# A change to a kernel

A Trainium2 kernel in raw Bass. Each change is traced through the code before it is run; then its result is given, and at the end why.

## The inputs

From the reference program:

~~~python
D_MODEL = 1024
BATCH = 1
SEQ = 256
DEPTH = 2
GRID_W = 64
CTX_LEN = 256
N_MIXERS = 4
EPS = 1e-6
ROPE_THETA = 10000.0
Q_BLOCK = 128
FNET_GROUPS = 8
FNET_GROUP_DIM = D_MODEL // FNET_GROUPS
DIFF_HEAD_DIM = 64
DIFF_HEADS = D_MODEL // (2 * DIFF_HEAD_DIM)
HGRN_EXPAND = 128
HGRN_HEADS = D_MODEL // HGRN_EXPAND
HGRN_HEAD_V = D_MODEL // HGRN_HEADS
HGRN_FORGET_DIM = HGRN_HEADS * HGRN_EXPAND
HGRN_CHUNK = 64
GQA_HEAD_DIM = 128
GQA_Q_HEADS = D_MODEL // GQA_HEAD_DIM
GQA_KV_HEADS = 2
GQA_GROUP = GQA_Q_HEADS // GQA_KV_HEADS
D_FF = -(-8 * D_MODEL // (3 * 256)) * 256
N_FNET_LAYERS = len(range(0, DEPTH, N_MIXERS))
N_DIFF_LAYERS = len(range(1, DEPTH, N_MIXERS))
N_HGRN_LAYERS = len(range(2, DEPTH, N_MIXERS))
N_GQA_LAYERS = len(range(3, DEPTH, N_MIXERS))
DEPTH_2 = 1
N_META = 16
MLA_HEADS = 8
MLA_NOPE = 128
MLA_ROPE = 64
MLA_V = 128
MLA_Q_RANK = 256
MLA_KV_RANK = 256
MLA_WIDTH = MLA_HEADS * MLA_V
ROPE_BASE = 10000.0
NA_HEADS = 16
NA_HEAD_DIM = 64
def setup_inputs(seed=0):
    out = dict(first_inputs(seed))
    for name, value in second_inputs(seed + 1).items():
        if name != "x":
            out[name + "_2"] = value
    return out
def setup_inputs(seed=0):
    import zlib
    import numpy as np
    out = dict(_drawn_inputs(seed))
    spreads = {}
    factors = {'fnet_b_out': 7.473,
     'diff_q_gain': 8.0,
     'diff_k_gain': 8.0,
     'diff_lambda': 2.975,
     'diff_subln_gain': 5.308,
     'norm_w_2': 5.962,
     'q_lat_norm_w_2': 8.0,
     'kv_lat_norm_w_2': 8.0,
     'mla_qn_w_2': 8.0,
     'mla_qpe_w_2': 8.0,
     'mla_kn_w_2': 8.0,
     'mla_kpe_w_2': 8.0,
     'na_q_norm_w_2': 8.0,
     'na_k_norm_w_2': 8.0,
     'na_meta_bias_2': 3.872}
    for name, (base, spread) in spreads.items():
        noise = np.random.default_rng([zlib.crc32(name.encode()), seed]).standard_normal(out[name].shape)
        drawn = base * np.exp(spread * noise) if base else spread * noise
        out[name] = jnp.asarray(drawn.astype(out[name].dtype))
    for name, factor in factors.items():
        out[name] = (out[name] * factor).astype(out[name].dtype)
    return out
~~~

## The kernel

This version passes the check below. Parts that the changes do not touch are left out, as marked.

~~~python
import math
from contextlib import ExitStack
import numpy as np
import concourse.bass as bass
from concourse import mybir
F32 = mybir.dt.float32
F32R = mybir.dt.float32r
ACT = mybir.ActivationFunctionType
ALU = mybir.AluOpType
AX_X = mybir.AxisListType.X
P = 128
D = 1024
KD = D // P
L = 256
# ... lines 15 to 24 left out
N_META = 16
L2 = L + N_META
MLA_HEADS, MLA_NOPE, MLA_ROPE, MLA_V, MLA_RANK = 8, 128, 64, 128, 256
NA_HEADS, NA_DIM, NA_WIN_R, NA_WIN_C = 16, 64, 8, 16
# ... lines 29 to 31 left out
SPLIT_SLOTS = 4
AHEAD = SPLIT_SLOTS
SLAB = 2048
HALF = SLAB // 2
# ... lines 36 to 38 left out
RUN = REL_C * (SLOTS_R - 1) + GRID_W
RUNS_AT = 6400
BIAS_W = N_META + SLOTS_R * GRID_W + N_META
def shape_tables():
    eye = np.eye(P)
    half = np.kron(np.eye(2), np.ones((64, 64)))
# ... lines 45 to 98 left out
    at, out = 0, {}
# ... lines 100 to 104 left out
G = slab_starts()
NAV_G = [G["mix"] + 2 * s for s in range(4)]
UQ_G = [G["mix"] + 1, G["mix"] + 3]
# ... lines 108 to 117 left out
    _group.update(first=len(ADA_SLABS), pairs_before=sum(x["n"] for x in ADA_GROUPS[:_g]))
    for _i, _slot in enumerate(_group["slots"]):
        ADA_SLABS.append(dict(group=_g, p=_i // 2, half=_i % 2, slot=_slot,
                              use=sum(x["slot"] == _slot for x in ADA_SLABS)))
# ... lines 122 to 127 left out
def build(nc, d, out):
    with ExitStack() as ctx:
# ... lines 130 to 133 left out
        ps = ctx.enter_context(nc.psum_tensor("ps", [P, 8, 512], F32))
# ... lines 135 to 137 left out
        HW = L2 + L
        hh = sb("hh", [P, KD, HW], F32R)
        hl = sb("hl", [P, KD, HW], F32R)
# ... lines 141 to 143 left out
        wh = sb("wh", [P, SPLIT_SLOTS, HALF], F32R)
        wl = sb("wl", [P, SPLIT_SLOTS, HALF], F32R)
        big = sb("big", [P, 13824])
        tab = sb("tab", [P, KEPT])
        ex = sb("ex", [P, 2, 2, 512])
        sq = sb("sq", [P, 2, HW])
        rstd = sb("rstd", [P, 2, HW])
        nrm = sb("nrm", [P, 2, HW])
        t1 = sb("t1", [P, L2])
# ... lines 153 to 164 left out
        gb = sb("gb", [P, KD, 2])
        cond = sb("cond", [P, 2 * KD])
        eps_c = sb("eps_c", [P, 1])
        sml = sb("sml", [P, 16])
        nm = sb("nm", [P, 3, 2])
# ... lines 170 to 175 stand in the diff
        for name in list(TABLE_COLS)[:N_KEPT]:
            T[name] = tab[:, at:at + TABLE_COLS[name]]
            at += TABLE_COLS[name]
        def view(at, n, pattern=None, **kw):
            v = big[:, at:at + n]
            return v.rearrange(pattern, **kw) if pattern else v
# ... lines 182 to 204 left out
        def ada_piece(buf):
            return ada_buf[buf // 2][:, buf % 2 * 1024:(buf % 2 + 1) * 1024].rearrange("p (k n) -> p k n", k=2)
        dq = view(0, 2048, "p (h n) -> p h n", h=8)
        dk = view(2048, 4096, "p (h n) -> p h n", h=8)
# ... lines 209 to 215 stand in the diff
        mg = view(9616, 2048, "p (h n) -> p h n", h=8)
        lat32 = ex[:].rearrange("p a b c -> p (a b c)")[:, 0:2 * HW].rearrange("p (k n) -> p k n", k=2)
        nq = view(0, 2048, "p (h n) -> p h n", h=8)
        nkx = view(2048, 8 * (L2 + N_META), "p (h n) -> p h n", h=8)
        ng = view(4352, 2048, "p (h n) -> p h n", h=8)
        runs = view(RUNS_AT, NA_HEADS * RUN, "p (h n) -> p h n", h=NA_HEADS)
        bias = view(RUNS_AT + NA_HEADS * RUN, 4 * BIAS_W, "p (s n) -> p s n", s=4)
        nv_real = view(11664, 2048, "p (t e) -> p t e", t=2)
        assert RUNS_AT + NA_HEADS * RUN + 4 * BIAS_W <= 11664
# ... lines 225 to 230 stand in the diff
            if at < 512:
                return tab[0:N_META, ROTARY_AT + at:ROTARY_AT + at + n]
            return x_ctx_flat[0:N_META, 6 * L + at - 512:6 * L + at - 512 + n]
        def par_of(name, k=0, n=1):
# ... lines 235 to 246 left out
        rounded = sem("half_rounded")
        split = sem("half_split")
# ... lines 249 to 263 left out
        v_ch = sem("dve_chain")
# ... lines 265 to 291 left out
        s_ucp = sem("unit_copied")
        s_urdy = sem("unit_ready")
        s_sc = sem("scores_done")
        s_mx = sem("row_max")
        s_ex = sem("exp_done")
        s_lam = sem("lambda_applied")
        s_w = sem("weights_ready")
        s_tr = sem("weights_turned")
        s_trc = sem("weights_copied")
        s_pv = sem("pv_done")
# ... lines 302 to 304 left out
        s_on = sem("o_scaled")
        s_or = sem("o_rounded")
        s_os = sem("o_split")
# ... lines 308 to 315 left out
        def positive(eng, s, value):
            if type(value) is int and value <= 0:
                return
            eng.wait_ge(s, value)
        def raw_half(at):
            g, half = divmod(at, 2)
            v = raw[:, g % RAW_SLOTS, :]
            if G["ffn0_out"] <= g < G["ffn0_out"] + 11 or G["ffn1_out"] <= g < G["ffn1_out"] + 11 \
                    or g >= G["out2"]:
                return v[:, half * D:(half + 1) * D], D, 1
            if g == G["kpe"]:
                return v[:, half * 256:(half + 1) * 256], 256, 1
# ... lines 328 to 333 stand in the diff
            return v.rearrange("p (k n) -> p k n", k=k) if k > 1 else v
# ... lines 335 to 345 stand in the diff
                         src.rearrange("(k p) n -> p k n", p=P)).then_inc(landed[at % RAW_SLOTS], 16)
        def tile_of(which, at, k, n):
            return which[:, at % SPLIT_SLOTS, 0:k * n].rearrange("p (k n) -> p k n", k=k)
        def product(o, w_hi, w_lo, m_hi, m_lo, first, last, **kw):
            nc.tensor.matmul(o, w_hi, m_hi, start=first, stop=False, **kw)
            nc.tensor.matmul(o, w_hi, m_lo, start=False, stop=False, **kw)
            return nc.tensor.matmul(o, w_lo, m_hi, start=False, stop=last, **kw)
# ... lines 353 to 368 left out
        NORMS = {
# ... lines 370 to 379 left out
        BASE, SPLIT_BASE, at = {}, {}, 0
# ... lines 381 to 432 left out
        def norm_dve(dve, name):
# ... lines 434 to 447 left out
            def shifted(k):
# ... lines 449 to 452 left out
                for _, off, w, _, shift in parts:
                    src = nrm[:, k % 2, at:at + w]
# ... lines 455 to 467 left out
        def squares_added(pool, name):
            n = sum(p[2] for p in NORMS[name][2])
            for k in range(1, N_ADDED):
# ... lines 471 to 476 left out
                nc.gpsimd.tensor_tensor(sq_acc[:, 0:n], first, sq[:, k % 2, 0:n], ALU.add).then_inc(s_added, 1)
# ... lines 478 to 483 left out
                    nc.tensor.matmul(ps[:, bank, 0:b - a], T["ones"], sq_acc[:, a:b], start=True, stop=False)\
# ... lines 485 to 488 left out
                ins = nc.tensor.matmul(ps[:, bank, 0:b - a], T["ones"], sq[:, k % 2, a:b], start=(k == 0),
                                       stop=(k == tiles - 1))
# ... lines 491 to 494 left out
        def unit(kind, q, k, col, cols, width, frees, **kw):
            return dict(kind=kind, q=q, k=k, col=col, cols=cols, w=width, frees=frees, **kw)
        def seg(dst, a, b):
            return (dst, a, b)
        DIFF_UNITS, LAT_UNITS, GATE_UNITS, MLA_UNITS, NA_GATE_UNITS, NA_UNITS = [], [], [], [], [], []
        for h in range(8):
            DIFF_UNITS.append(unit("head", 2 * G["diff_k"] + h, KD, 0, P, NT, 1,
                                   red="half", dim=64, gain="dk", rope=("cos_d", "sin_d", L),
                                   out=[seg(dk[:, h, L:NT], L, NT)], dst=dk[:, h, 0:L]))
        for h in range(8):
            DIFF_UNITS.append(unit("head", 2 * G["diff_q"] + h, KD, 0, P, L, 1,
                                   red="half", dim=64, gain="dq", rope=("cos_d", "sin_d", L), out=[],
                                   dst=dq[:, h, :]))
        for s in range(4):
# ... lines 509 to 533 stand in the diff
                         dst=nv_of(t, s * 256, 256)) for t in range(3)]
        na_v = [na_value_units(s) for s in range(4)]
        MLA_UNITS.append(na_v[0][0])
        for s in range(4):
# ... lines 538 to 546 stand in the diff
        for m in range(8):
            GATE_UNITS.append(unit("silu", 2 * G["gmla"] + m, KD, 0, P, L, 1, dst=mg[:, m, :]))
        for m in range(8):
            NA_UNITS.append(unit("head", 2 * G["naq"] + m, KD, 0, P, L, 1, red="half",
                                 dim=64, gain="naq", rope=None, out=[seg(nq[:, m, :], 0, L)]))
        for m in range(8):
            NA_UNITS.append(unit("head", 2 * G["nak"] + m, KD, 0, P, L2, 1, red="half",
                                 dim=64, gain="nak", rope=None,
# ... lines 555 to 577 left out
        def unit_out(u):
            bank = u["u"] % 3
            if u["kind"] == "token":
                return ps[0:u["w"], bank, 0:u["cols"]]
            return ps[0:u["cols"], bank, 0:u["w"]]
# ... lines 583 to 587 left out
        def unit_start(pe, u, first_of_half):
            if first_of_half:
                pe.wait_ge(split, u["q"] + 1)
            if u["u"] >= 3:
# ... lines 592 to 594 left out
                else:
                    pe.wait_ge(s_ucp, v["c"] + 1)
        def unit_tile(u, k):
            mh, ml = (ah, al) if "src" in u else (hh, hl)
# ... lines 599 to 601 left out
            first, last = k == 0, k == u["k"] - 1
            if u["kind"] == "token":
# ... lines 604 to 611 left out
                        return w[:, at:at + 2, k * P:(k + 1) * P]
                oo = o.rearrange("p (h e) -> p h e", h=2)
                nc.tensor.matmul(oo, mh[:, k, tok], cols(wh), start=first, stop=False)
                nc.tensor.matmul(oo, mh[:, k, tok], cols(wl), start=False, stop=False)
                ins = nc.tensor.matmul(oo, ml[:, k, tok], cols(wh), start=False, stop=last)
# ... lines 617 to 624 stand in the diff
                c = slice(u["col"], u["col"] + u["cols"])
                m = slice(off, off + u["w"])
                ins = product(o, whv[:, k, c], wlv[:, k, c], mh[:, k, m], ml[:, k, m], first, last)
            if last:
                if u["frees"]:
# ... lines 630 to 632 left out
        def units_pe(pe, phase, h_base=None, before=0):
            for i in range(len(phase) + 2):
# ... lines 635 to 652 left out
                if 2 <= i and phase[i - 2].get("rope"):
# ... lines 654 to 657 left out
                    nc.tensor.matmul(ps[0:m, 5 + u["r"] % 2, 0:w], T["rot"][0:m, 0:m],
                                     nrm[0:m, u["h"] % 2, 0:w], start=True, stop=True).then_inc(s_urot, 1)
# ... lines 660 to 666 left out
        def units_act(act, link, phase):
            for i in range(len(phase) + 1):
                if i < len(phase):
                    u = phase[i]
                    unit_done(act, u)
                    if u["kind"] == "head":
                        positive(act, s_usum, u["h"] - 1)
                        nc.scalar.activation(sq[0:u["cols"], u["h"] % 2, 0:u["w"]], unit_out(u),
# ... lines 675 to 681 stand in the diff
                    act.wait_ge(s_usum, u["h"] + 1)
                    positive(act, s_unrm, u["h"])
                    link(nc.scalar.activation(rstd[0:m, 1, 0:w], ps[0:m, 3 + u["h"] % 2, 0:w], ACT.Ln,
                                              bias=eps_c[0:m, 0:1], scale=1.0 / u["dim"]))
                    nc.scalar.activation(rstd[0:m, 0, 0:w], rstd[0:m, 1, 0:w], ACT.Exp,
                                         scale=-0.5).then_inc(s_urs, 1)
                for q in halves_after(phase, i):
                    round_next(act, q)
        def units_dve(dve, link, phase):
            for i in range(len(phase) + 2):
                if 1 <= i <= len(phase) and phase[i - 1]["kind"] == "head":
# ... lines 693 to 697 left out
                    if u["rope"]:
                        w = u["rope"][2]
                        old = [v for v in ROPED if v["h"] == u["h"] - 2]
                        if old:
                            dve.wait_ge(s_urdy, old[0]["r"] + 1)
# ... lines 703 to 708 left out
                if i >= 2 and phase[i - 2].get("rope"):
# ... lines 710 to 712 left out
                    dve.wait_ge(s_unrm, u["h"] + 1)
                    positive(dve, s_urdy, u["r"])
                    tile = nrm[0:m, u["h"] % 2, 0:w]
                    link(nc.vector.tensor_tensor(t1[0:m, 0:w], tile, T[cos][0:m, 0:w], ALU.mult))
# ... lines 717 to 723 stand in the diff
            if done:
                dve.wait_ge(s_urdy, done[-1]["r"] + 1)
        def chunk_plan(keys):
# ... lines 727 to 733 stand in the diff
        for name, a in ATT.items():
            a.update(name=name, steps=2 * a["heads"], s0=step_base, h0=head_base, g0=group_base, m0=map_base)
            a["groups"] = a["heads"] // a["pair"]
            step_base += a["steps"]
            head_base += a["heads"]
            group_base += a["groups"]
# ... lines 740 to 754 stand in the diff
            return ps[:, 6 + f % 2, 0:L]
        def att_pe(pe, a, tail=None):
            for i in range(a["steps"] + 6):
                if i < a["steps"]:
                    h, t = divmod(i, 2)
                    if i >= 2:
                        pe.wait_ge(s_ex, a["m0"] + (i - 1) * a["maps"])
                    for c in range(a["maps"]):
                        pairs = scores_of(a, h, t, c)
                        for j, (w, m) in enumerate(pairs):
                            ins = nc.tensor.matmul(ps[:, score_bank(a, i, c), 0:a["keys"]], w, m,
                                                   start=(j == 0), stop=(j == len(pairs) - 1))
                    ins.then_inc(s_sc, 1)
                if i % 2 == 1 and 0 <= (i - 5) // 2 < a["heads"]:
                    h = (i - 5) // 2
                    f = h // a["pair"]
                    pe.wait_ge(s_trc, a["s0"] + 2 * h + 2)
                    if h % a["pair"] == 0:
                        positive(pe, s_on, a["g0"] + f - 1)
                    part = P // a["pair"]
                    row = h % a["pair"] * part
                    plan = chunk_plan(a["keys"])
                    for j, (_, n) in enumerate(plan):
                        ins = nc.tensor.matmul(o_psum(a, f)[row:row + part, :], values_of(a, h, j, n),
                                               turned(a)[0:n, h % 2, j, :], start=(j == 0), stop=(j == len(plan) - 1))
                    ins.then_inc(s_pv, 1)
                if a["name"] == "diff" and i % 2 == 0 and 0 <= (i - 6) // 2 < a["heads"]:
                    sub_sum(pe, a, (i - 6) // 2)
                if 2 <= i < a["steps"] + 2:
                    j0 = i - 2
                    pe.wait_ge(s_w, a["s0"] + j0 + 1)
                    positive(pe, s_trc, a["s0"] + j0 - 1)
                    for j, (at, n) in enumerate(chunk_plan(a["keys"])):
                        ins = nc.tensor.transpose(ps[0:n, 4 + j0 % 2, j * P:(j + 1) * P],
                                                  a["ex"][:, j0 % a["deep"], 0, at:at + n], T["ident"])
                    ins.then_inc(s_tr, 1)
                if tail:
                    tail(i)
        def sub_sum(pe, a, h):
            pe.wait_ge(s_osq, h + 1)
            nc.tensor.matmul(ps[:, 6 + h % 2, L:2 * L], T["ones"], sq[:, h % 2, 0:L], start=True,
                             stop=True).then_inc(s_osum, 1)
        def att_act(act, link, a):
            diff = a["name"] == "diff"
            for i in range(a["steps"] + 10):
                if i < a["steps"]:
                    for c in range(a["maps"]):
                        act.wait_ge(s_mx, a["s0"] + i + 1)
                        src = ps[:, score_bank(a, i, c), 0:a["keys"]]
                        r = i % a["deep"]
                        if i >= a["deep"]:
                            act.wait_ge(s_tr, a["s0"] + i - a["deep"] + 1)
                        nc.scalar.activation(a["ex"][:, r, c, 0:a["keys"]], src, ACT.Exp,
                                             bias=nm[:, r, c:c + 1],
                                             accum_out=sm[:, r, c:c + 1]).then_inc(s_ex, 1)
                if 2 <= i < a["steps"] + 2:
                    j0 = i - 2
                    h, t = divmod(j0, 2)
                    act.wait_ge(s_tr, a["s0"] + j0 + 1)
                    if h >= 2:
                        act.wait_ge(s_pv, a["h0"] + h - 1)
                    full = [c for c in chunk_plan(a["keys"]) if c[1] == P]
                    ins = nc.scalar.activation(
                        turned(a)[:, h % 2, 0:len(full), t * P:(t + 1) * P],
                        ps[:, 4 + j0 % 2, 0:len(full) * P].rearrange("p (c n) -> p c n", c=len(full)), ACT.Copy)
                    if len(full) < len(chunk_plan(a["keys"])):
                        ins = nc.scalar.activation(turned(a)[0:N_META, h % 2, len(full), t * P:(t + 1) * P],
                                                   ps[0:N_META, 4 + j0 % 2, len(full) * P:(len(full) + 1) * P],
                                                   ACT.Copy)
                    ins.then_inc(s_trc, 1)
                if diff and i % 2 == 1 and 0 <= (i - 5) // 2 < a["heads"]:
                    h = (i - 5) // 2
                    act.wait_ge(s_pv, a["h0"] + h + 1)
                    positive(act, s_osum, h - 1)
                    nc.scalar.activation(sq[:, h % 2, 0:L], o_psum(a, h), ACT.Square).then_inc(s_osq, 1)
                if diff and i % 2 == 0 and 0 <= (i - 6) // 2 < a["heads"]:
                    h = (i - 6) // 2
                    act.wait_ge(s_osum, h + 1)
                    positive(act, s_on, h)
                    link(nc.scalar.activation(rstd[:, 1, 0:L], ps[:, 6 + h % 2, L:2 * L], ACT.Ln, bias=eps_c[:, 0:1],
                                              scale=1.0 / P))
                    nc.scalar.activation(rstd[:, 0, 0:L], rstd[:, 1, 0:L], ACT.Exp, scale=-0.5)\
                        .then_inc(s_ors, 1)
                f, rest = divmod(i - (8 if diff else 2 * a["pair"] + 4), 2 * a["pair"])
# ... lines 839 to 851 stand in the diff
            n, deep, exp = a["keys"], a["deep"], a["ex"]
            def inverse(i):
                dve.wait_ge(s_ex, a["m0"] + (i + 1) * a["maps"])
                return mark(nc.vector.reciprocal(rc[:, i % deep, 0:a["maps"]], sm[:, i % deep, 0:a["maps"]]))
            def weights(i, inverted):
                j = i % deep
                dve.wait_ge(v_ch, inverted)
                if diff:
# ... lines 860 to 864 left out
                    nc.vector.scalar_tensor_tensor(out=exp[:, j, 0, 0:n], in0=exp[:, j, 1, 0:n],
                                                   scalar=rc[:, j, 1:2], in1=exp[:, j, 0, 0:n],
                                                   op0=ALU.mult, op1=ALU.add).then_inc(s_w, 1)
                else:
                    nc.vector.tensor_scalar(exp[:, j, 0, 0:n], exp[:, j, 0, 0:n], rc[:, j, 0:1], None,
                                            ALU.mult).then_inc(s_w, 1)
            for i in range(a["steps"] + 10):
                if i < a["steps"]:
                    dve.wait_ge(s_sc, a["s0"] + i + 1)
                if 1 <= i <= a["steps"] and not diff:
                    inverted = inverse(i - 1)
                if i < a["steps"]:
                    b = score_bank(a, i, 0)
                    nc.vector.tensor_reduce(nm[:, i % deep, 0:a["maps"]], ps[:, b:b + a["maps"], 0:n], AX_X,
                                            ALU.max, negate=True).then_inc(s_mx, 1)
# ... lines 880 to 883 left out
                if diff:
                    if i % 2 == 1 and 0 <= (i - 7) // 2 < a["groups"]:
# ... lines 886 to 888 left out
                        nc.vector.scalar_tensor_tensor(out=nrm[:, f % 2, 0:L], in0=o_psum(a, f),
                                                       scalar=subg[:, 0:1], in1=rstd[:, 0, 0:L],
                                                       op0=ALU.mult, op1=ALU.mult).then_inc(s_on, 1)
                    if i % 2 == 1 and 0 <= (i - 9) // 2 < a["groups"]:
                        o_split(dve, a, (i - 9) // 2)
                else:
                    per = 2 * a["pair"]
                    f, rest = divmod(i - per - 3, per)
                    if rest == 0 and 0 <= f < a["groups"]:
                        dve.wait_ge(s_pv, a["h0"] + a["pair"] * (f + 1))
                        positive(dve, s_os, a["g0"] + f - 1)
                        nc.vector.tensor_tensor(nrm[:, f % 2, 0:L], o_psum(a, f), mg[:, f, :],
                                                ALU.mult).then_inc(s_on, 1)
# ... lines 902 to 907 stand in the diff
            return NA_S0 + 2 * (i + 1)
        def na_pe(pe, tail):
            for i in range(NA_STEPS + 4):
                if i < NA_STEPS:
                    f, t = divmod(i, 2)
                    off = N_META if t == 0 else 0
                    if i >= 2:
                        pe.wait_ge(s_mx, na_max_done(i - 2))
# ... lines 916 to 919 left out
                    ins.then_inc(s_sc, 1)
                if 2 <= i < NA_STEPS + 2:
                    j0 = i - 2
                    main, meta = (0, L) if j0 % 2 == 0 else (N_META, 0)
                    pe.wait_ge(s_w, NA_S0 + j0 + 1)
                    if j0 >= 2:
                        pe.wait_ge(s_trc, NA_S0 + j0 - 1)
# ... lines 927 to 930 left out
                if i % 2 == 0 and 0 <= (i - 4) // 2 < 8:
                    f = (i - 4) // 2
                    pe.wait_ge(s_trc, NA_S0 + 2 * f + 2)
                    if f >= 1:
                        pe.wait_ge(s_on, NA_G0 + f)
# ... lines 936 to 939 left out
                    ins.then_inc(s_pv, 1)
                if 2 <= i < NA_STEPS + 2:
                    if j0 >= 1:
                        pe.wait_ge(s_trc, NA_S0 + j0)
# ... lines 944 to 946 left out
                    ins.then_inc(s_tr, 1)
                tail(i)
        def na_act(act):
            for i in range(NA_STEPS + 5):
                if i < NA_STEPS:
                    for c in range(2):
                        act.wait_ge(s_mx, na_max_done(i) - 1 + c)
                        nc.scalar.activation(ex3[:, i % 3, c, :], ex3[:, i % 3, c, :], ACT.Exp, scale=-1.0,
                                             bias=nm[:, i % 3, c:c + 1],
                                             accum_out=sm[:, i % 3, c:c + 1]).then_inc(s_ex, 1)
                if 2 <= i < NA_STEPS + 2:
                    j0 = i - 2
# ... lines 959 to 1188 left out
        def _(act):
            def link(ins):
                a_count[0] += 1
                ins.then_inc(a_ch, 1)
                act.wait_ge(a_ch, a_count[0])
# ... lines 1194 to 1314 left out
            ffn_out(1, G["ffn1_out"], L, "second")
            units_act(act, link, LAT_UNITS)
            act.wait_ge(s_ucp, LAT_UNITS[-1]["c"] + 1)
            norm_act(act, link, "lat")
# ... lines 1319 to 1325 stand in the diff
            na_act(act)
            round_next(act, 2 * G["out2"], 16)
            act.wait_ge(s_top, 1)
            nc.scalar.activation(big[:, 0:512], ps[:, 0, :], ACT.Copy).then_inc(s_fo, 1)
            act.wait_ge(used, 2 * G["end"])
            nc.scalar.activation(big[:, D:D + 512], ps[:, 2, :], ACT.Copy).then_inc(s_fo, 1)
        @block.vector
        def _(dve):
            def link(ins):
                v_count[0] += 1
                ins.then_inc(v_ch, 1)
                dve.wait_ge(v_ch, v_count[0])
            def mark(ins):
                v_count[0] += 1
                ins.then_inc(v_ch, 1)
                return v_count[0]
# ... lines 1342 to 1361 left out
            def ada_group_out(gi):
# ... lines 1363 to 1365 left out
                nc.vector.tensor_tensor(
# ... lines 1367 to 1369 left out
                    ALU.add).then_inc(s_adav, n)
# ... lines 1371 to 1587 left out
                            act_split(1, k, k, L, 0)
            ffn1_turn(0, q1)
            with dve.Fori(0, 4) as i:
                for t in range(2):
                    ffn1_turn(2 * i + 1 + t, q1 + 4 + 4 * t)
            for t in (9, 10):
                ffn1_turn(t, q1 + 4 * t)
            ffn_out(1, G["ffn1_out"], L, "second")
            units_dve(dve, link, LAT_UNITS)
# ... lines 1597 to 1603 stand in the diff
            split_next(dve, 2 * G["out2"], 16)
            dve.wait_ge(s_top, 1)
            nc.vector.tensor_copy(big[:, 512:D], ps[:, 1, :]).then_inc(s_fov, 1)
            dve.wait_ge(used, 2 * G["end"])
            nc.vector.tensor_copy(big[:, D + 512:2 * D], ps[:, 3, :]).then_inc(s_fov, 1)
        @block.tensor
        def _(pe):
            pe.wait_ge(s_rows, 48)
            nc.tensor.transpose(ps[:, 0, 0:N_ADA], rows[0:N_ADA, 0:P], T["ident"][0:N_ADA, 0:N_ADA])
            nc.tensor.transpose(ps[:, 0, N_ADA:N_ADA + N_PAR], rows[0:N_PAR, P:2 * P],
                                T["ident"][0:N_PAR, 0:N_PAR]).then_inc(s_turn, 1)
            pe.wait_ge(s_turn_v, 2)
            for c in range(2):
                ins = nc.tensor.matmul(ps[:, 3 - 2 * c, c:c + 1], T["ones"][64 * c:64 * c + 64, :],
                                       sml[64 * c:64 * c + 64, 0:1], start=True, stop=True)
            ins.then_inc(s_turn, 1)
            def ada_slab(i):
                slab = ADA_SLABS[i]
                group = ADA_GROUPS[slab["group"]]
                first, last = i == group["first"], i == group["end"] - 1
# ... lines 1624 to 1628 left out
                    ins = nc.tensor.matmul(ps[32 * j:32 * j + 32, 6, :], condw[:, 4 * slab["half"] + j, at:at + 32],
                                           ada_slot(slab["slot"])[:, j, :], start=first, stop=last)
# ... lines 1631 to 1850 left out
            pe.wait_ge(s_urdy, 16)
            pe.wait_ge(s_ucp, 16)
            steps = ATT["diff"]["steps"]
            diff_out = [2 * G["diff_out"] + m for m in range(KD)]
            def head_split(k):
                pe.wait_ge(s_os, k + 1)
            def diff_tail(i):
                if i in (steps + 1, steps + 3):
                    pe.wait_ge(s_ex, ATT["diff"]["maps"] * steps)
# ... lines 1860 to 1882 left out
            units_pe(pe, GATE_UNITS, before=1)
            pe.wait_ge(s_h, BASE["lat"] + 2)
            units_pe(pe, MLA_UNITS)
            pe.wait_ge(s_urdy, ROPED[-1]["r"] + 1)
# ... lines 1887 to 1900 stand in the diff
            pe.wait_ge(s_ucp, NA_GATE_UNITS[-1]["c"] + 1)
            def out_half(k):
# ... lines 1903 to 1909 stand in the diff
                            nc.tensor.matmul(ps[:, 2 * t + m // 4, m % 4 * P:(m % 4 + 1) * P],
                                             x_lat[:, m, t * P:(t + 1) * P], T["ident"], start=False,
                                             stop=False, skip_group_check=True)
                for t in range(2):
# ... lines 1914 to 1925 left out
            def na_tail(i):
                if i == NA_STEPS + 1:
                    pe.wait_ge(s_mx, na_max_done(NA_STEPS - 1))
# ... lines 1929 to 1966 left out
~~~

## The check

Each version is built for the chip and then run in the instruction-level simulator with its race detector on. The run must end, and the outputs must be finite and agree with the reference within bounds. A version can fail by a data race, a semaphore race, a deadlock, NaN or inf, wrong values, a read of memory that it has not written, or a refusal by the build. The simulator fills memory that was never written with NaN and refuses most reads of bytes that still belong to an earlier tile.

## Change 1, to the kernel above

~~~diff
--- before.py
+++ after.py
@@ -170,6 +170,8 @@
         sm = sb("sm", [P, 3, 2])
         rc = sb("rc", [P, 3, 2])
         ex3 = ex[:].rearrange("p a b c -> p (a b c)")[:, 0:6 * L2].rearrange("p (s c n) -> p s c n", s=3, c=2)
+        PAIR = L2 + N_META
+        exm = ex[:].rearrange("p a b c -> p (a b c)")[:, 0:3 * 2 * PAIR].rearrange("p (s n) -> p s n", s=3)
         meta_b = sb("meta_b", [P, NA_HEADS * N_META])
         subg = sb("subg", [P, 1])
         T, at = {}, 0
@@ -209,7 +211,7 @@
         dv = view(6144, 4096, "p (t e) -> p t e", t=4)
         exd = view(10240, 3072, "p (s c n) -> p s c n", s=3, c=2)
         qn = view(0, 2048, "p (h n) -> p h n", h=8)
-        qp = view(2048, 2048, "p (h n) -> p h n", h=8)
+        qp = view(2048, 1024, "p (f n) -> p f n", f=4)
         kn = view(4096, 8 * L2, "p (h n) -> p h n", h=8)
         kp = view(6272, L2)
         mv = view(6544, 3072, "p (t e) -> p t e", t=3)
@@ -225,6 +227,8 @@
         x_ctx_flat = x_ctx[:].rearrange("p k n -> p (k n)")
         wT = x_ctx_flat.rearrange("p (s c n) -> p s c n", s=2, c=4)
         wT3 = x_ctx_flat[:, 0:6 * L].rearrange("p (s c n) -> p s c n", s=2, c=3)
+        wT2 = x_ctx_flat[:, 0:4 * L].rearrange("p (c j n) -> p c j n", c=2, j=2)
+        wTm = x_ctx_flat[0:32 + N_META, 4 * L:5 * L]
         def nv_of(t, at, n):
             if t < 2:
                 return nv_real[:, t, at:at + n]
@@ -328,6 +332,19 @@
             k, n = (2, 768) if g in UQ_G else (2, 1024) if g in UKV_G else (KD, 256)
             v = v[:, 0:k * n].rearrange("p (k n) -> p k n", k=k)[:, :, half * n // 2:(half + 1) * n // 2]
             return v, k * n // 2, k
+        def half_parts(at):
+            v = raw_half(at)[0]
+            g = at // 2
+            if g == G["kpe"]:
+                v = v.rearrange("p (k n) -> p k n", k=4)
+                pair = bass.AP(tensor=v.tensor, offset=v.offset, ap=[v.ap[0], v.ap[1], [0, 2], v.ap[2]])
+                return [(pair, lambda w: w[:, at % SPLIT_SLOTS, 0:512].rearrange("p (k c n) -> p k c n", k=4, c=2))]
+            if g in UQ_G:
+                heads = v.rearrange("p k (h n) -> p k h n", h=2)
+                return [(heads[:, :, :, a:b], lambda w, a=a, b=b: w[:, at % SPLIT_SLOTS, 0:768]
+                         .rearrange("p (k n) -> p k n", k=2)[:, :, 2 * a:2 * b]
+                         .rearrange("p k (h n) -> p k h n", h=2)) for a, b in ((0, MLA_NOPE), (MLA_NOPE, MLA_NOPE + MLA_ROPE))]
+            return [(v, lambda w: split_half(w, at))]
         def split_half(which, at):
             _, n, k = raw_half(at)
             v = which[:, at % SPLIT_SLOTS, 0:n]
@@ -335,11 +352,14 @@
         def round_half(act, q, at):
             act.wait_ge(landed[at // 2 % RAW_SLOTS], 2 * (q - at) + 16 * (at // 2 // RAW_SLOTS + 1))
             positive(act, used, q - SPLIT_SLOTS + 1)
-            nc.scalar.activation(split_half(wh, at), raw_half(at)[0], ACT.Copy).then_inc(rounded, 1)
+            for v, place in half_parts(at):
+                ins = nc.scalar.activation(place(wh), v, ACT.Copy)
+            ins.then_inc(rounded, 1)
         def split_low(dve, q, at):
             dve.wait_ge(rounded, q + 1)
-            nc.vector.tensor_tensor(split_half(wl, at), raw_half(at)[0], split_half(wh, at).bitcast(F32),
-                                    ALU.subtract).then_inc(split, 1)
+            for v, place in half_parts(at):
+                ins = nc.vector.tensor_tensor(place(wl), v, place(wh).bitcast(F32), ALU.subtract)
+            ins.then_inc(split, 1)
         def load_slab(sp, g, at, src, k, n):
             positive(sp, split, 2 * (g - RAW_SLOTS + 1))
             sp.dma_start(raw[:, at % RAW_SLOTS, 0:k * n].rearrange("p (k n) -> p k n", k=k),
@@ -509,25 +529,31 @@
             for t in range(4):
                 DIFF_UNITS.append(unit("token", 2 * (G["diff_v"] + s) + 1, KD, 0, 256, P, 2 * (t == 3), tok=t * P,
                                        dst=dv[:, t, s * 256:(s + 1) * 256]))
-        LAT_UNITS.append(unit("head", 2 * G["kpe"] + 1, KD, 0, MLA_ROPE, L2, 2, red="ones", dim=64,
-                              gain="kpe", rope=("cos_m", "sin_m", L2), out=[], dst=kp[0:MLA_ROPE, :]))
+        LAT_UNITS.append(unit("head", 2 * G["kpe"] + 1, KD, 0, P, L2, 2, red="half", dim=64,
+                              gain="kpe", rope=("cos_m", "sin_m", L2), out=[],
+                              dst=[(slice(0, 64), slice(0, L2), kp[0:64, :]),
+                                   (slice(64, P), slice(0, L), kp[64:P, N_META:L2]),
+                                   (slice(64, P), slice(L, L2), kp[64:P, 0:N_META])]))
         for m in range(2):
             LAT_UNITS.append(unit("copy", 2 * G["lat"] + m, KD, 0, P, L, 1, dst=lat32[:, m, 0:L]))
         for m in range(2):
             LAT_UNITS.append(unit("copy", 2 * G["lat"] + 2 + m, KD, 0, P, L2, 1, dst=lat32[:, m, L:HW]))
         hd = MLA_NOPE + MLA_ROPE
-        def query_units(h):
-            q = 2 * UQ_G[h // 4] + h // 2 % 2
-            return [unit("head", q, 2, h % 2 * hd, P, L, 0, red="ones", dim=128, gain="qn", rope=None,
-                         out=[seg(qn[:, h, :], 0, L)], src=0),
-                    unit("head", q, 2, h % 2 * hd + P, MLA_ROPE, L, h % 2, red="ones", dim=64, gain="qpe",
-                         rope=("cos_m", "sin_m", L), out=[], dst=qp[0:MLA_ROPE, h, :], src=0)]
+        def query_units(f):
+            q = 2 * UQ_G[f // 2] + f % 2
+            return [unit("head", q, 2, j * MLA_NOPE, P, L, 0, red="ones", dim=128, gain="qn", rope=None,
+                         out=[seg(qn[:, 2 * f + j, :], 0, L)], src=0) for j in range(2)] + \
+                   [unit("head", q, 2, 2 * MLA_NOPE, P, L, 1, red="half", dim=64, gain="qpe",
+                         rope=("cos_m", "sin_m", L), out=[], dst=qp[:, f, :], src=0)]
         def key_value_units(h2):
             q = 2 * UKV_G[h2 // 2] + h2 % 2
             keys = [unit("head", q, 2, j * 256, P, L2, 0, red="ones", dim=128, gain="kn", rope=None,
-                         out=[seg(kn[:, 2 * h2 + j, :], 0, L2)], src=L) for j in range(2)]
+                         out=[seg(kn[:, 2 * h2 + j, :], 0, L2)] if j == 0 else
+                         [seg(kn[:, 2 * h2 + j, 0:N_META], L, L2), seg(kn[:, 2 * h2 + j, N_META:L2], 0, L)],
+                         src=L) for j in range(2)]
             values = [unit("token", q, 2, None, 256, P if t < 2 else N_META, int(t == 2), tok=L + t * P, src=L,
-                           dst=mv[0:(P if t < 2 else N_META), t, h2 * 256:(h2 + 1) * 256]) for t in range(3)]
+                           dst=mv[:, t, h2 * 256:(h2 + 1) * 256] if t < 2 else
+                           [mv[32 * c:32 * c + N_META, 2, h2 * P:(h2 + 1) * P] for c in range(2)]) for t in range(3)]
             return keys + values
         def na_value_units(s):
             return [unit("token", 2 * NAV_G[s] + 1, KD, 0, 256, P if t < 2 else N_META, 2 * (t == 2), tok=t * P,
@@ -538,9 +564,8 @@
             second, third = na_v[s][1:]
             ahead = [na_v[s + 1][0]] if s < 3 else []
             if s < 2:
-                a = query_units(4 * s) + query_units(4 * s + 1)
-                b = query_units(4 * s + 2) + query_units(4 * s + 3)
-                MLA_UNITS += a[:1] + [second] + a[1:3] + [third] + a[3:] + b[:3] + ahead + b[3:]
+                a, b = query_units(2 * s), query_units(2 * s + 1)
+                MLA_UNITS += a[:1] + [second] + a[1:2] + [third] + a[2:] + b[:2] + ahead + b[2:]
             else:
                 a, b = key_value_units(2 * s - 4), key_value_units(2 * s - 3)
                 MLA_UNITS += a[:1] + [second] + a[1:2] + [third] + a[2:] + b[:3] + ahead + b[3:]
@@ -617,8 +642,8 @@
             elif q == 2 * G["kpe"] + 1:
                 at = q - 1 + k // 4
                 m = slice(off, off + u["w"])
-                ins = product(o, tile_of(wh, at, 4, MLA_ROPE)[:, k % 4, :],
-                              tile_of(wl, at, 4, MLA_ROPE)[:, k % 4, :], mh[:, k, m], ml[:, k, m], first, last)
+                ins = product(o, tile_of(wh, at, 4, P)[:, k % 4, :], tile_of(wl, at, 4, P)[:, k % 4, :],
+                              mh[:, k, m], ml[:, k, m], first, last)
             else:
                 n = P if u["k"] == KD else (384 if q // 2 in UQ_G else 512)
                 whv, wlv = tile_of(wh, q, u["k"], n), tile_of(wl, q, u["k"], n)
@@ -675,7 +700,12 @@
                                              ACT.Square).then_inc(s_usq, 1)
                     else:
                         f = ACT.Silu if u["kind"] == "silu" else ACT.Copy
-                        nc.scalar.activation(u["dst"], unit_out(u), f).then_inc(s_ucp, 1)
+                        if type(u["dst"]) is list:
+                            for c, place in enumerate(u["dst"]):
+                                ins = nc.scalar.activation(place, unit_out(u)[:, c * P:(c + 1) * P], f)
+                        else:
+                            ins = nc.scalar.activation(u["dst"], unit_out(u), f)
+                        ins.then_inc(s_ucp, 1)
                 if i >= 1 and phase[i - 1]["kind"] == "head":
                     u = phase[i - 1]
                     m, w = u["cols"], u["w"]
@@ -717,7 +747,9 @@
                     dve.wait_ge(s_urot, u["r"] + 1)
                     link(nc.vector.tensor_tensor(tile, ps[0:m, 5 + u["r"] % 2, 0:w], T[sin][0:m, 0:w],
                                                  ALU.mult))
-                    nc.vector.tensor_tensor(u["dst"], t1[0:m, 0:w], tile, ALU.add).then_inc(s_urdy, 1)
+                    for r, n, place in u["dst"] if type(u["dst"]) is list else [(slice(0, m), slice(0, w), u["dst"])]:
+                        ins = nc.vector.tensor_tensor(place, t1[r, n], tile[r, n], ALU.add)
+                    ins.then_inc(s_urdy, 1)
                 for q in halves_after(phase, i):
                     split_next(dve, q)
             done = [u for u in phase if u.get("rope")]
@@ -727,7 +759,7 @@
             return [(a, min(P, keys - a)) for a in range(0, keys, P)]
         ATT = {
             "diff": dict(heads=8, maps=2, keys=NT, scale=DIFF_DIM ** -0.5, pair=1, deep=3, ex=exd),
-            "mla": dict(heads=8, maps=1, keys=L2, scale=(MLA_NOPE + MLA_ROPE) ** -0.5, pair=1, deep=2, ex=ex),
+            "mla": dict(heads=4, maps=2, keys=L2, scale=(MLA_NOPE + MLA_ROPE) ** -0.5, pair=1),
             "na": dict(heads=8, maps=2, keys=L2, scale=NA_DIM ** -0.5, pair=1),
         }
         step_base = head_base = group_base = map_base = 0
@@ -740,15 +772,12 @@
             map_base += a["maps"] * a["steps"]
         def scores_of(a, h, t, c):
             q = slice(t * P, (t + 1) * P)
-            if a["name"] == "diff":
-                r = slice(64 * c, 64 * c + 64)
-                return [(dq[r, h, q], dk[r, h, :])]
-            return [(qn[:, h, q], kn[:, h, :]), (qp[0:MLA_ROPE, h, q], kp[0:MLA_ROPE, :])]
+            r = slice(64 * c, 64 * c + 64)
+            return [(dq[r, h, q], dk[r, h, :])]
         def values_of(a, h, j, n):
-            v = dv if a["name"] == "diff" else mv
-            return v[0:n, j, h * P:(h + 1) * P]
+            return dv[0:n, j, h * P:(h + 1) * P]
         def turned(a):
-            return wT if a["name"] == "diff" else wT3
+            return wT
         def score_bank(a, i, c):
             return (i % 2) * a["maps"] + c
         def o_psum(a, f):
@@ -839,13 +868,17 @@
                 if rest == 0 and 0 <= f < a["groups"]:
                     o_round(act, a, f)
         def o_out(a, f, which):
-            return which[:, f, L2:L2 + L] if a["name"] == "mla" else which[:, f, 0:L]
+            return which[:, 2 * f:2 * f + 2, L2:L2 + L] if a["name"] == "mla" else which[:, f, 0:L]
+        def o_scaled(a, f):
+            if a["name"] == "mla":
+                return nrm[:, f % 2, 0:2 * L].rearrange("p (c n) -> p c n", c=2)
+            return nrm[:, f % 2, 0:L]
         def o_round(act, a, f):
             act.wait_ge(s_on, a["g0"] + f + 1)
-            nc.scalar.activation(o_out(a, f, hh), nrm[:, f % 2, 0:L], ACT.Copy).then_inc(s_or, 1)
+            nc.scalar.activation(o_out(a, f, hh), o_scaled(a, f), ACT.Copy).then_inc(s_or, 1)
         def o_split(dve, a, f):
             dve.wait_ge(s_or, a["g0"] + f + 1)
-            nc.vector.tensor_tensor(o_out(a, f, hl), nrm[:, f % 2, 0:L], o_out(a, f, hh).bitcast(F32),
+            nc.vector.tensor_tensor(o_out(a, f, hl), o_scaled(a, f), o_out(a, f, hh).bitcast(F32),
                                     ALU.subtract).then_inc(s_os, 1)
         def att_dve(dve, link, mark, a):
             diff = a["name"] == "diff"
@@ -902,6 +935,96 @@
                     f, rest = divmod(i - per - 5, per)
                     if rest == 0 and 0 <= f < a["groups"]:
                         o_split(dve, a, f)
+        A_MLA = ATT["mla"]
+        MLA_STEPS, MLA_S0, MLA_M0, MLA_G0, MLA_H0 = (A_MLA[x] for x in ("steps", "s0", "m0", "g0", "h0"))
+        def mla_pe(pe, tail):
+            for i in range(MLA_STEPS + 4):
+                if i < MLA_STEPS:
+                    f, t = divmod(i, 2)
+                    q = slice(t * P, (t + 1) * P)
+                    if i >= 2:
+                        pe.wait_ge(s_ex, MLA_M0 + 2 * (i - 1))
+                    for c in range(2):
+                        nc.tensor.matmul(ps[:, (i % 2) * 2 + c, 0:L2], qn[:, 2 * f + c, q], kn[:, 2 * f + c, :],
+                                         start=True, stop=False)
+                    for c in range(2):
+                        r = slice(64 * c, 64 * c + 64)
+                        ins = nc.tensor.matmul(ps[:, (i % 2) * 2 + c, 0:L2], qp[r, f, q], kp[r, :],
+                                               start=False, stop=True)
+                    ins.then_inc(s_sc, 1)
+                if 2 <= i < MLA_STEPS + 2:
+                    j0 = i - 2
+                    pe.wait_ge(s_w, MLA_S0 + j0 + 1)
+                    if j0 >= 2:
+                        pe.wait_ge(s_trc, MLA_S0 + j0 - 1)
+                    for c in range(2):
+                        for j in range(2):
+                            at = c * (PAIR + N_META) + j * P
+                            nc.tensor.transpose(ps[:, 4 + j0 % 2, (2 * c + j) * P:(2 * c + j + 1) * P],
+                                                exm[:, j0 % 3, at:at + P], T["ident"])
+                    nc.tensor.transpose(ps[0:32 + N_META, 6 + j0 % 2, L:L + P], exm[:, j0 % 3, L:L2 + 2 * N_META],
+                                        T["ident"]).then_inc(s_tr, 1)
+                if i % 2 == 0 and 0 <= (i - 4) // 2 < 4:
+                    f = (i - 4) // 2
+                    pe.wait_ge(s_trc, MLA_S0 + 2 * f + 2)
+                    if f >= 1:
+                        pe.wait_ge(s_on, MLA_G0 + f)
+                    for c in range(2):
+                        for j in range(2):
+                            nc.tensor.matmul(ps[:, 6 + c, 0:L], mv[:, j, (2 * f + c) * P:(2 * f + c + 1) * P],
+                                             wT2[:, c, j, :], start=(j == 0), stop=False)
+                    for c in range(2):
+                        r = slice(32 * c, 32 * c + N_META)
+                        ins = nc.tensor.matmul(ps[:, 6 + c, 0:L], mv[r, 2, f * P:(f + 1) * P], wTm[r, :],
+                                               start=False, stop=True)
+                    ins.then_inc(s_pv, 1)
+                tail(i)
+        def mla_act(act):
+            for i in range(MLA_STEPS + 5):
+                if i < MLA_STEPS:
+                    act.wait_ge(s_mx, MLA_S0 + i + 1)
+                    if i >= 3:
+                        act.wait_ge(s_tr, MLA_S0 + i - 2)
+                    for c in range(2):
+                        nc.scalar.activation(exm[:, i % 3, c * PAIR:c * PAIR + L2], ps[:, (i % 2) * 2 + c, 0:L2],
+                                             ACT.Exp, bias=nm[:, i % 3, c:c + 1],
+                                             accum_out=sm[:, i % 3, c:c + 1]).then_inc(s_ex, 1)
+                if 2 <= i < MLA_STEPS + 2:
+                    j0 = i - 2
+                    f, t = divmod(j0, 2)
+                    act.wait_ge(s_tr, MLA_S0 + j0 + 1)
+                    if f >= 1:
+                        act.wait_ge(s_pv, MLA_H0 + f)
+                    nc.scalar.activation(wT2[:, :, :, t * P:(t + 1) * P],
+                                         ps[:, 4 + j0 % 2, :].rearrange("p (c j n) -> p c j n", c=2, j=2), ACT.Copy)
+                    nc.scalar.activation(wTm[:, t * P:(t + 1) * P], ps[0:32 + N_META, 6 + j0 % 2, L:L + P],
+                                         ACT.Copy).then_inc(s_trc, 1)
+                if i % 2 == 0 and 0 <= (i - 6) // 2 < 4:
+                    o_round(act, A_MLA, (i - 6) // 2)
+        def mla_dve(dve, link, mark):
+            for r in range(3):
+                link(nc.vector.memset(exm[:, r, L2:PAIR], 0.0))
+            for i in range(MLA_STEPS + 6):
+                if i < MLA_STEPS:
+                    dve.wait_ge(s_sc, MLA_S0 + i + 1)
+                    b = (i % 2) * 2
+                    nc.vector.tensor_reduce(nm[:, i % 3, 0:2], ps[:, b:b + 2, 0:L2], AX_X, ALU.max,
+                                            negate=True).then_inc(s_mx, 1)
+                if 1 <= i <= MLA_STEPS:
+                    j = i - 1
+                    dve.wait_ge(s_ex, MLA_M0 + 2 * i)
+                    dve.wait_ge(v_ch, mark(nc.vector.reciprocal(rc[:, j % 3, 0:2], sm[:, j % 3, 0:2])))
+                    w = exm[:, j % 3, :].rearrange("p (c n) -> p c n", c=2)[:, :, 0:L2]
+                    nc.vector.tensor_tensor(w, w, bass.AP(tensor=rc, offset=2 * (j % 3), ap=[[6, P], [1, 2], [0, L2]]),
+                                            ALU.mult).then_inc(s_w, 1)
+                if i % 2 == 1 and 0 <= (i - 5) // 2 < 4:
+                    f = (i - 5) // 2
+                    dve.wait_ge(s_pv, MLA_H0 + f + 1)
+                    positive(dve, s_os, MLA_G0 + f - 1)
+                    nc.vector.tensor_tensor(o_scaled(A_MLA, f), ps[:, 6:8, 0:L], mg[:, 2 * f:2 * f + 2, :],
+                                            ALU.mult).then_inc(s_on, 1)
+                if i % 2 == 1 and 0 <= (i - 7) // 2 < 4:
+                    o_split(dve, A_MLA, (i - 7) // 2)
         A_NA = ATT["na"]
         NA_STEPS, NA_S0, NA_M0, NA_G0, NA_H0 = A_NA["steps"], A_NA["s0"], A_NA["m0"], A_NA["g0"], A_NA["h0"]
         def na_max_done(i):
@@ -1319,7 +1442,7 @@
             units_act(act, link, GATE_UNITS)
             exp_and_ln()
             units_act(act, link, MLA_UNITS)
-            att_act(act, link, ATT["mla"])
+            mla_act(act)
             units_act(act, link, NA_GATE_UNITS)
             exp_and_ln()
             units_act(act, link, NA_UNITS)
@@ -1597,7 +1720,7 @@
             norm_dve(dve, "lat")
             units_dve(dve, link, GATE_UNITS)
             units_dve(dve, link, MLA_UNITS)
-            att_dve(dve, link, mark, ATT["mla"])
+            mla_dve(dve, link, mark)
             units_dve(dve, link, NA_GATE_UNITS)
             units_dve(dve, link, NA_UNITS)
             na_dve(dve, mark)
@@ -1887,14 +2010,13 @@
             pe.wait_ge(s_unrm, max(u["h"] for u in MLA_UNITS if u["kind"] == "head") + 1)
             pe.wait_ge(s_ucp, max(u["c"] for u in MLA_UNITS if "c" in u) + 1)
             def mla_tail(i):
-                a = ATT["mla"]
-                if a["steps"] <= i < a["steps"] + 3:
-                    pe.wait_ge(s_ex, a["m0"] + a["steps"])
-                    u = NA_GATE_UNITS[i - a["steps"]]
+                if MLA_STEPS <= i < MLA_STEPS + 3:
+                    pe.wait_ge(s_ex, MLA_M0 + 2 * MLA_STEPS)
+                    u = NA_GATE_UNITS[i - MLA_STEPS]
                     unit_start(pe, u, True)
                     for k in range(KD):
                         unit_tile(u, k)
-            att_pe(pe, ATT["mla"], mla_tail)
+            mla_pe(pe, mla_tail)
             units_pe(pe, NA_GATE_UNITS, before=3)
             units_pe(pe, NA_UNITS)
             pe.wait_ge(s_unrm, max(u["h"] for u in NA_UNITS if u["kind"] == "head") + 1)
@@ -1903,7 +2025,7 @@
                 q = 2 * G["out2"] + k
                 pe.wait_ge(split, q + 1)
                 if k >= 8:
-                    pe.wait_ge(s_os, 16 + k - 8 + 1)
+                    pe.wait_ge(s_os, NA_G0 + k - 8 + 1)
                 if k == 1:
                     for t in range(2):
                         for m in range(KD):
~~~

### Trace

1. Hunks in diff order.
   - `exm` over `ex`: three slots of 2*288 columns.
   - `qp` becomes four pair tiles. `wT2` and `wTm` go over `x_ctx_flat`.
   - `half_parts` reorders the kpe and UQ weights when they are rounded and split.
   - LAT, query and key units are repacked. `kp` gets two halves, odd `kn` puts meta first, and the `mv` meta rows sit at partitions 0 and 32.
   - Unit order changes, and kpe tiles become 128 columns.
   - `units_act` and `units_dve` accept list destinations.
   - `ATT["mla"]` becomes 4 heads with 2 maps. `scores_of`, `values_of` and `turned` are diff only.
   - `o_out` and `o_scaled` handle pairs.
   - `mla_pe`, `mla_act` and `mla_dve` are new: banks 0-7, `s_sc s_mx s_ex s_w s_tr s_trc s_pv s_on s_or s_os v_ch`.
   - The callers are switched, and the out2 wait is rebased to `NA_G0`.

2. Sizes. `exm` needs 3*576 = 1728 of the 2048 columns of `ex`. `nrm[:, f % 2, 0:2 * L]` takes 512 of HW = 528. `wT2` is 0..1023 and `wTm` 1024..1279 of `x_ctx_flat`, while the NA meta values begin at 6L = 1536. `kp` is 6272..6543 and `mv` starts at 6544. A rounded kpe half takes 512 of 1024 columns. All fit.

3. Are the key orders consistent? Even heads hold real keys 0..255, then meta. For odd heads `kn[:, ..., 0:N_META]` takes source columns 256..271 and `N_META:L2` takes 0..255; `kp[64:P, ...]` is permuted the same way. In `exm`, c=0 is 0..271, the pad is 272..287 and c=1 is 288..559. The transposes start at 0, 128, 304 and 432, exactly the real keys. The last takes `L:L2 + 2 * N_META` = 256..303: meta, pad, meta. It lands on rows 0..15, 16..31 and 32..47, matching `mv[32 * c:32 * c + N_META, 2, ...]`. The values agree.

4. Is the pad written before PE reads it? `nc.vector.memset(exm[:, r, L2:PAIR], 0.0)` covers 272..287 of each slot before any `s_w`, and PE waits for `s_w`. Exp writes 0..271 and 288..559, never the pad. Columns 560..575 are never read. No unwritten read.

5. Weight reorder. A UQ half is [2, 384]: heads at 0..191 and 192..383. Part (0,128) goes to 0..255 and part (128,192) to 256..383, matching the unit columns `j * MLA_NOPE` and `2 * MLA_NOPE`. The kpe step-0 dimension duplicates 64 columns on a read, a legal input. Rotary tables and gains on rows 64..127 for `cos_m`, `kpe` and `qpe` are in left-out lines; no finding rests on them. Each list destination increments once, on its last instruction; ScalarE and VectorE queues are strict FIFO in the Trainium skill's PSUM page, so that last increment also stands for the earlier writes.

6. Small operands. The `rc` pattern `[[6, P], [1, 2], [0, L2]]`, offset 2*(j%3), reads the right reciprocal per map. `nm` slot i%3 is rewritten in DVE trip i, after trip i-1 waited `s_ex` through step i-2; exp i-3 is done. `exm` reuse waits `s_tr` ≥ S0+i-2, so step i-3 is transposed. These close.

7. Deadlock? Trip 4 of PE: PV 0 wants `s_trc` S0+2, which ACT gives in trips 2 and 3, where f=0 needs no `s_pv`. ACT trip 4 copies j0=2, f=1, and wants `s_pv` H0+1, given by PE trip 4. DVE trip 5 wants `s_pv` H0+1. ACT trip 6 copies j0=4 and wants H0+2, from PE trip 6, which wants `s_on` G0+1 from DVE trip 5. The last PV is PE trip 10, scaled in DVE trip 11, rounded in ACT trip 12 and split in DVE trip 13; all ranges reach these. No cycle.

8. Accumulation. In a PE trip the meta transpose to `6 + j0 % 2` is issued before the PV block, and the PV block opens and finishes without a transpose between. The transpose therefore cannot clear a half-finished sum's bits. The meta matmuls on rows 0 and 32 go to banks 6 and 7, so two row tiles do not share a bank.

9. Bank sharing: PV output uses columns 0..255 of banks 6 and 7, and the meta transpose uses columns 256..383 of the same banks on partitions 0..47. Does ACT's meta read meet PE's PV write? In even trip i, the copy of j0=i-2 waits for `s_pv` of the PV in that trip; PV itself waits for copies through j0=i-3. Ordered.

10. Does PE's meta transpose meet DVE's PV read? DVE trip 2f+5 does `nc.vector.tensor_tensor(o_scaled(A_MLA, f), ps[:, 6:8, 0:L], ...)`. With f=0 this is DVE trip 5. PE trip 5 transposes j0=3 into bank 7. Its waits are: scores `s_ex` through step 3; `s_w` ≥ S0+4; `s_trc` ≥ S0+2. `s_w` number 4 comes from j=3, DVE trip 4, before the trip 5 read. Copies 0 and 1 come before PV 0. Step 3's exp needs only DVE trip 3's maximum. None needs `s_on` G0+1. PE next waits for `s_on` in the PV block of trip 6, after trip 6 has also transposed j0=4 into bank 6; the `s_w` for j=4 is in DVE trip 5 but ahead of the read.

11. So the PE write at bank 7, columns 256..383, quadrants 0 and 1, and the DVE read of bank 7, columns 0..255, all quadrants, are unordered. The Trainium skill's PSUM page says two engines on one bank and quadrant collide even at disjoint columns, reads against reads included.

12. The same place for ACT: its copy of j0=2 reads bank 6, columns 256..383, after `s_pv` H0+1, the very increment that releases the DVE read of bank 6. Nothing separates these two reads either. The pattern repeats at f=1 and f=2 (PE trips 7 and 9, transposes j0=5 and 7).

13. Out2: `NA_G0` = 8+4 = 12 replaces 16, in step with 4 MLA groups. This closes.

14. Weighing: layout, counts and slots hold. The unordered bank 6/7 accesses stand on the printed waits from the first pair on, and bytes never overlap, so the outcome turns on bank-level detection. The check has a bank conflict in the race class; the forecast is a PSUM conflict between the meta transposes or their copies and the output scaling.

Verdict before the run: it fails with a data race (chance of passing: 30 in 100).

### Result

The version failed with a data race.

~~~text
PsumBankConflict: PSUM bank conflict (core 0): DVE READ(ps) and the earlier Activation READ(ps) both use PSUM bank 6, partitions 0-31, and nothing orders them: the earlier instruction is Activation instruction #722 and engine DVE is only synchronized with Activation instructions through #720.
Prior Instruction I-2551 : ACT Activation out=[dt.float32@x_ctx_set+1024:[[2048, 48], [1, 128]]] in=[dt.float32@ps_set+3328:[[4096, 48], [1, 128]], 0, 1, 0] func=ActivationFunctionType.Copy  update:S[weights_copied]++1
Current Instruction I-5147 : DVE TensorTensor wait:S[o_split]>=7 out=[dt.float32@nrm_set:[[1056, 128], [1, 512]]] in=[dt.float32@ps_set+3072:[[4096, 128], [512, 2], [1, 256]], dt.float32@big_set+9616:[[13824, 128], [1, 512]]] op=AluOpType.mult  update:S[o_scaled]++1
~~~

## Trying a fix

Step 12, with step 10 for the PE side: Activation #722 is the j0=2 `wTm` copy (offset 3328, bank 6), and the DVE TensorTensor waiting `o_split` >= 7 is f=0. Both transposes after each PV need `s_on` first; scaling must move one trip earlier to avoid deadlock.

~~~diff
--- before.py
+++ after.py
@@ -963,6 +963,4 @@
                             nc.tensor.transpose(ps[:, 4 + j0 % 2, (2 * c + j) * P:(2 * c + j + 1) * P],
                                                 exm[:, j0 % 3, at:at + P], T["ident"])
-                    nc.tensor.transpose(ps[0:32 + N_META, 6 + j0 % 2, L:L + P], exm[:, j0 % 3, L:L2 + 2 * N_META],
-                                        T["ident"]).then_inc(s_tr, 1)
                 if i % 2 == 0 and 0 <= (i - 4) // 2 < 4:
                     f = (i - 4) // 2
@@ -979,4 +977,9 @@
                                                start=False, stop=True)
                     ins.then_inc(s_pv, 1)
+                if 2 <= i < MLA_STEPS + 2:
+                    if j0 >= 2:
+                        pe.wait_ge(s_on, MLA_G0 + j0 // 2)
+                    nc.tensor.transpose(ps[0:32 + N_META, 6 + j0 % 2, L:L + P], exm[:, j0 % 3, L:L2 + 2 * N_META],
+                                        T["ident"]).then_inc(s_tr, 1)
                 tail(i)
         def mla_act(act):
@@ -1018,6 +1021,6 @@
                     nc.vector.tensor_tensor(w, w, bass.AP(tensor=rc, offset=2 * (j % 3), ap=[[6, P], [1, 2], [0, L2]]),
                                             ALU.mult).then_inc(s_w, 1)
-                if i % 2 == 1 and 0 <= (i - 5) // 2 < 4:
-                    f = (i - 5) // 2
+                if i % 2 == 0 and 0 <= (i - 4) // 2 < 4:
+                    f = (i - 4) // 2
                     dve.wait_ge(s_pv, MLA_H0 + f + 1)
                     positive(dve, s_os, MLA_G0 + f - 1)
~~~

Meta transposes 2f+2 and 2f+3 now follow the read of output f through `s_on`, and their copies follow through `s_tr`; copies through 2f+1 already precede PV f. The new wait asks DVE trip 2f+4, whose scores PE issued earlier in its own trip 2f+4, so no cycle appears. What remains is a fault hidden until now, such as the left-out rotary tables or gains on rows 64 to 127. Chance of passing: 80 in 100.

The patched version passed the check.

The run confirms both orders in the simulator; the patched version was not run on a chip. No run tested the three hunks apart. The patch cures the fault, and the scaling of output f can no longer run beside meta transposes 2f+3 and 2f+4 or beside the copies of 2f+2 and 2f+3, which change 1 left unordered with it. "after each PV" is false: none follows PV 3. "whose scores PE issued earlier" fails at f=2, since trip 8 has no scores. "must move" holds only for this placement.

## Why change 1 failed

The rule is that two engines' accesses to one PSUM bank and 32-partition quadrant need an order even when their columns are disjoint. The Trainium skill's PSUM page counts reads against reads, with an error status and mostly wrong data as the result; on a chip the collision happens only when the two accesses overlap in time. Before the change, `att_pe` sent every key chunk, meta included, to bank `4 + j0 % 2`, and during the MLA attention banks 6 and 7 held only the output sums.

The trace in hindsight. Step 12 decided it, naming the very pair that the message shows. Step 10's "needs only DVE trip 3's maximum" is false: the exp of step 3 also waits `act.wait_ge(s_tr, MLA_S0 + i - 2)`, S0+1, which PE's trip 2 supplies. The argument survives. Step 10's own pair, PE's transposes of j0=3 and j0=4 against the scaling of f=0, follows from the printed waits, though no message showed it; the patched version orders it through `s_on`. The message bears out step 13's G0 of 8. Step 5 left rotary tables and gains to left-out lines; the patched version, with the same `kpe` and `qpe` units, settles them in the simulator.

To carry over. When a change puts a second use in the spare columns of a PSUM bank, list every reader and writer by bank and 32-partition quadrant, reads included, and look for accesses of two engines that no wait orders. Two engines released by the same increment are one place to look.
